# A change to a kernel

A Trainium2 kernel in Tile. Each change is traced through the code before it is run; then its result is given, and at the end why.

## The inputs

From the reference program:

~~~python
D_MODEL = 1024
BATCH = 1
SEQ = 256
DEPTH = 2
N_MIXERS = 2
SB_HEADS = 16
SB_HEAD_DIM = D_MODEL // SB_HEADS
Q_BLOCK = 128
D_RNN = (D_MODEL * 5) // 4
LRU_BLOCKS = 10
LRU_BLOCK_W = D_RNN // LRU_BLOCKS
CONV_W = 4
LRU_C = 8.0
D_FF = ((8 * D_MODEL // 3 + 127) // 128) * 128
N_SUB = 3
MACARON_W = 0.5
EPS = 1e-6
N_SB_LAYERS = (DEPTH + 1) // 2
N_LRU_LAYERS = DEPTH // 2
kernel_name = "hybrid_stickbreak_rglru_macaron_adaln"
_drawn_inputs = setup_inputs
def setup_inputs(seed: int = 0) -> dict:
    key = jax.random.key(seed)
    ks = jax.random.split(key, 24)
    D = D_MODEL
    f32 = jnp.float32
    nrm = lambda k, shape, s: jax.random.normal(k, shape, f32) * s
    x = nrm(ks[0], (BATCH, SEQ, D), 1.0)
    c = nrm(ks[1], (BATCH, D), 1.0)
    mod_w = nrm(ks[2], (DEPTH, D, N_SUB * 3 * D), 0.2 * D ** -0.5)
    mod_b = nrm(ks[3], (DEPTH, N_SUB * 3 * D), 0.05)
    norm_g = 1.0 + nrm(ks[4], (DEPTH, N_SUB, D), 0.02)
    ffn_w_gu = nrm(ks[5], (DEPTH, 2, D, 2 * D_FF), D ** -0.5)
    ffn_w_down = nrm(ks[6], (DEPTH, 2, D_FF, D), D_FF ** -0.5)
    sb_w_qkv = nrm(ks[7], (N_SB_LAYERS, D, 3 * D), D ** -0.5)
    sb_w_o = nrm(ks[8], (N_SB_LAYERS, D, D), D ** -0.5)
    lru_w_in = nrm(ks[9], (N_LRU_LAYERS, D, 2 * D_RNN), D ** -0.5)
    lru_conv_w = nrm(ks[10], (N_LRU_LAYERS, CONV_W, D_RNN), CONV_W ** -0.5)
    lru_conv_b = nrm(ks[11], (N_LRU_LAYERS, D_RNN), 0.02)
    lru_w_r = nrm(ks[12], (N_LRU_LAYERS, LRU_BLOCKS, LRU_BLOCK_W, LRU_BLOCK_W), LRU_BLOCK_W ** -0.5)
    lru_b_r = nrm(ks[13], (N_LRU_LAYERS, D_RNN), 0.1)
    lru_w_i = nrm(ks[14], (N_LRU_LAYERS, LRU_BLOCKS, LRU_BLOCK_W, LRU_BLOCK_W), LRU_BLOCK_W ** -0.5)
    lru_b_i = nrm(ks[15], (N_LRU_LAYERS, D_RNN), 0.1)
    a_c = jax.random.uniform(ks[16], (N_LRU_LAYERS, D_RNN), f32, 0.9, 0.999)
    a0 = a_c ** (1.0 / LRU_C)
    lru_lambda = jnp.log(a0) - jnp.log1p(-a0)
    lru_w_out = nrm(ks[17], (N_LRU_LAYERS, D_RNN, D), D_RNN ** -0.5)
    final_norm_g = 1.0 + nrm(ks[18], (D,), 0.02)
    return {"x": x, "c": c, "mod_w": mod_w, "mod_b": mod_b, "norm_g": norm_g,
            "ffn_w_gu": ffn_w_gu, "ffn_w_down": ffn_w_down,
            "sb_w_qkv": sb_w_qkv, "sb_w_o": sb_w_o,
            "lru_w_in": lru_w_in, "lru_conv_w": lru_conv_w, "lru_conv_b": lru_conv_b,
            "lru_w_r": lru_w_r, "lru_b_r": lru_b_r, "lru_w_i": lru_w_i, "lru_b_i": lru_b_i,
            "lru_lambda": lru_lambda, "lru_w_out": lru_w_out, "final_norm_g": final_norm_g}
def setup_inputs(seed=0):
    import zlib
    import numpy as np
    out = dict(_drawn_inputs(seed))
    spreads = {}
    factors = {'lru_b_r': 8.0, 'lru_b_i': 3.405, 'final_norm_g': 2.909}
    for name, (base, spread) in spreads.items():
        noise = np.random.default_rng([zlib.crc32(name.encode()), seed]).standard_normal(out[name].shape)
        drawn = base * np.exp(spread * noise) if base else spread * noise
        out[name] = __import__('jax').numpy.asarray(drawn.astype(out[name].dtype))
    for name, factor in factors.items():
        out[name] = (out[name] * factor).astype(out[name].dtype)
    return out
~~~

## The kernel

This version passes the check below. Parts that the changes do not touch are left out, as marked.

~~~python
from contextlib import ExitStack
import concourse.bass as bass
import concourse.tile as tile
from concourse import mybir
from concourse._compat import with_exitstack
F32 = mybir.dt.float32
F32R = mybir.dt.float32r
BF16 = mybir.dt.bfloat16
AF = mybir.ActivationFunctionType
ALU = mybir.AluOpType
PSUM = bass.MemoryType.PSUM
P = 128
T = 256
TX = T + 2
D = 1024
KD = D // P
DFF = 2816
NF = DFF // P
DR = 1280
NR = DR // P
NB = NR // 2
S = 384
EPS = 1e-6
NEG = -1e30
LRU_C = 8.0
MAC = 0.5
CH = 2048
HALF = 1024
SQ = 8
NFIRST = 2
LAT0, RATE0, RATE = 950.0, 390.0, 360.0
SMALL = (0, 7)
EARLY, MID, LATE = 4, 4, 18
KICK0, PLAIN = (1, 3, 5, 7), 4
HXPAD, HKPAD, ARPAD = 112, 16, 56
SKIP = 1
KICKS = (2, 3, 7, 9, 11, 15, 19)
OFF_NG = 0
OFF_MB = OFF_NG + 6 * KD
OFF_FG = OFF_MB + 2 * 9 * KD
OFF_CW = OFF_FG + KD
OFF_CB = OFF_CW + 4 * NR
OFF_BR = OFF_CB + NR
OFF_BI = OFF_BR + NR
OFF_LAM = OFF_BI + NR
NPAR = OFF_LAM + NR
NP0 = OFF_MB + 3 * KD
TABLES = {
    "silu": "silu_and_others",
# ... lines 50 to 52 left out
    "exp": "exp_and_others",
    "gelu": "gelu_apprx_tanh_and_others",
}
TABLE_NS = 1283.0
CELL = P
LOOK, MARGIN = 6, 500.0
class Space:
    def __init__(self, name, cells, view, prev=()):
        self.name, self.cells, self.view, self.prev = name, cells, view, prev
        self.queue, self.head, self.live = [], 0, 0
        self.exclusive = False
        self.last = 0.0
        self.free = [0.0] * cells
    def fit(self, n):
        best = None
        for a in range(self.cells - n + 1):
            part = self.free[a : a + n]
            if None in part:
                continue
            t = max(part)
            if best is None or t < best[0]:
                best = (t, a)
        return best
    def drained(self):
        return self.head == len(self.queue) and self.live == 0
class Buf:
    def __init__(self, space=None, n=1, ap=None, name=""):
        self.space, self.n, self.fixed, self.name = space, n, ap, name
        self.at, self.uses, self.hist, self.all, self.users = None, 0, {}, [], []
    def __call__(self):
        return self.fixed if self.fixed is not None else self.space.view(self.at, self.n)
class Op:
    __slots__ = ("eng", "cost", "fn", "deps", "succ", "left", "ready", "allocs", "bufs", "table", "prio", "nominal",
                 "start", "end", "seq", "soft", "lat")
LAT = {"PE": 230.0, "ACT": 210.0, "DVE": 170.0, "DMA": 3500.0, "POOL": 200.0}
START = {"PE": 1170.0, "DVE": 2840.0, "ACT": 1960.0, "DMA": 2300.0}
SAME = {"PE": 0.0, "ACT": 140.0, "DVE": 60.0, "DMA": 0.0, "POOL": 100.0}
class Program:
    def __init__(self):
        self.ops, self.loads = [], {}
        self.pe = 0.0
    def op(self, eng, cost, fn, r=(), w=(), after=(), table=None, lat=None):
        o = Op()
        o.eng, o.cost, o.fn, o.table, o.lat = eng, cost, fn, table, lat
        o.deps, o.succ, o.allocs, o.seq = {}, [], [], len(self.ops)
        o.nominal = self.pe if eng == "PE" else None
        if eng == "PE":
            self.pe += cost
            self.last_pe = o
        bufs = set()
        for acc, write in ((r, False), (w, True)):
            for b in acc:
                b, part = b if isinstance(b, tuple) else (b, None)
                bufs.add(b)
                if write and b.space is not None and not b.hist:
                    o.allocs.append(b)
                    b.space.queue.append(b)
                parts = list(b.hist) if part is None else [part, None]
                for q in parts:
                    h = b.hist.get(q)
                    if h is None:
                        continue
                    if h[0] is not None:
                        o.deps[h[0]] = True
                    if write:
                        for x in h[1]:
                            o.deps.setdefault(x, False)
                if write:
                    if part is None:
                        b.hist = {None: [o, []]}
                    else:
                        b.hist[part] = [o, []]
                else:
                    b.hist.setdefault(part, [None, []])[1].append(o)
        for x in after:
            o.deps.setdefault(x, False)
        o.deps.pop(o, None)
        for b in bufs:
            b.uses += 1
            b.users.append(o)
            if b.space is not None and b.space.exclusive:
                for x in b.all:
                    if x.eng != eng:
                        o.deps[x] = True
                b.all.append(o)
        o.bufs = bufs
        self.ops.append(o)
        return o
    @staticmethod
    def lag(a, b, data):
        if a.eng == b.eng:
            return SAME[a.eng] if data else 0.0
        return (a.lat or LAT[a.eng]) if data else 100.0
    def schedule(self):
# ... lines 147 to 153 left out
        for sp in spaces:
# ... lines 155 to 182 left out
        table = None
# ... lines 184 to 317 left out
        return sorted(order, key=lambda o: o.start)
def c_act(n, psum=False, ptr=0):
    return (51.0 if psum else 93.0) + 0.8333 * n + 93.0 * ptr
def c_dve(n):
    return 68.0 + 1.042 * n
def c_mm(n, passes=3):
    return (432.0 if passes == 4 else 114.0 * passes) * max(n, 256) / 256
def c_dma(n, rate=RATE):
    return n * P * 4 / rate + 20.0
@with_exitstack
def trunk(ctx, tc, xT, cb, par, modw, gu0, gu, wdn, qk, wv, wo, win, wri, wout, out):
    nc = tc.nc
    act, dve, pe, pool, sp = nc.scalar, nc.vector, nc.tensor, nc.gpsimd, nc.sync
    ctx.enter_context(tc.manual_schedule())
    pr = Program()
    const = ctx.enter_context(tc.tile_pool(name="const", bufs=1))
    psum = ctx.enter_context(tc.tile_pool(name="ps", bufs=1, space=PSUM))
    def f32(ap):
        return ap.bitcast(F32)
    def ring(name, n, cols, dt=F32, pl=const, pitch=0):
        if pitch:
            whole = pl.tile([P, n * pitch], dt, tag=name, name=name)
            tiles = [whole[:, i * pitch : i * pitch + cols] for i in range(n)]
        else:
            tiles = [pl.tile([P, cols], dt, tag=f"{name}{i}", name=f"{name}{i}") for i in range(n)]
        return Space(name, n, lambda at, _: tiles[at]), tiles
# ... lines 344 to 349 left out
    const.tile([P, HXPAD], F32, tag="pad0", name="pad0")
    hxr, _ = ring("hx", 20, TX, F32R, pitch=320)
    const.tile([P, HKPAD], F32, tag="pad2", name="pad2")
# ... lines 353 to 362 left out
    xbr, xbt = ring("xb", 2, T + 4)
    phase = {"tiles": None, "stack": None, "now": -1}
    phases = []
    def new_phase(r_cells, f_cells, dts=(F32R, F32)):
        k = len(phases)
        prev = phases[-1]["spaces"] if phases else ()
        ph = {"size": (r_cells, f_cells), "dts": dts}
        def view(which):
            def v(at, n):
                enter(k)
                return phase["tiles"][which][:, at * CELL : (at + n) * CELL]
            return v
        ph["spaces"] = tuple(
            Space(f"ph{k}{n}", c, view(i), prev) for i, (n, c) in enumerate((("r", r_cells), ("f", f_cells))))
        phases.append(ph)
        return ph["spaces"]
    def enter(k):
        if phase["now"] == k:
            return
        assert phase["now"] == k - 1
        if phase["stack"] is not None:
            phase["stack"].close()
        st = ExitStack()
        pl = st.enter_context(tc.tile_pool(name=f"ph{k}", bufs=1, reuse_waits="tile"))
        tiles = []
        for n, c, dt in zip("rf", phases[k]["size"], phases[k]["dts"]):
            tiles.append(pl.tile([P, c * CELL], dt, name=f"arena{n}{k}") if c else None)
        phase.update(tiles=tiles, stack=st, now=k)
    def fixed(name, cols, dt=F32):
        return const.tile([P, cols], dt, tag=name, name=name)
# ... lines 393 to 395 left out
    pars = Buf(ap=fixed("pars", NPAR))
# ... lines 397 to 424 left out
    psp = Buf(ap=fixed("psp", NR))
    def col(off, n=1):
        return pars()[:, off : off + n]
    for l in range(2):
# ... lines 429 to 432 left out
    gbias = Buf(ap=fixed("gbias", KD))
    fixed("pad1", ARPAD)
    def dma(dst, src, n, w, after=(), lat=None, rate=RATE):
        return pr.op("DMA", c_dma(n, rate), lambda: sp.dma_start(dst(), src), w=w, after=after, lat=lat)
    def act_dma(dst, src, r, w, lat=2600.0):
        return pr.op("ACT", 60.0, lambda: act.dma_start(dst(), src), r, w, lat=lat)
    def A(o, i, f, n, r, w, table=None, psum=False, ptr=0, after=(), **kw):
        def fn():
            act.activation(o(), i(), f, **{k: (v() if callable(v) else v) for k, v in kw.items()})
        return pr.op("ACT", c_act(n, psum, ptr), fn, r, w, after, table)
    def V(fn, n, r, w, cost=None, ptr=0):
        return pr.op("DVE", cost or c_dve(n) + 62.0 * ptr, fn, r, w)
    def load(src, n, name, chain=None, size=HALF, plain=0):
        raw = Buf(rawr, name=f"raw_{name}")
        part = None
        if chain is None:
            dma(lambda: raw()[:, :n], src, n, [raw])
        res = []
        for a in range(0, n, size):
            m = min(n - a, size)
            if chain is not None:
                part = a
                chain(lambda a=a, m=m: raw()[:, a : a + m], src[:, a : a + m], m, [(raw, a)])
            if len(res) < plain:
                res.append((raw, part))
                continue
            h, lo = Buf(whr, name=f"wh_{name}"), Buf(wlr, name=f"wl_{name}")
            def fh(h=h, a=a, m=m):
                act.activation(h()[:, :m], raw()[:, a : a + m], AF.Copy)
            def fl(h=h, lo=lo, a=a, m=m):
                dve.tensor_tensor(lo()[:, :m], raw()[:, a : a + m], f32(h()[:, :m]), ALU.subtract)
            pr.op("ACT", c_act(m), fh, [(raw, part)], [h])
            V(fl, m, [(raw, part), h], [lo])
            res.append((h, lo))
        return res
    class Acc:
        def __init__(self, name):
            self.b = Buf(banks, name=name)
            self.started = False
        def group(self, part, o, w, wc, xs, xc, stop, parts=(None,), passes=(0, 1, 2)):
# ... lines 473 to 476 left out
            xh, xl = xs
            def fn():
                seq = ((wh, xh), (wh, xl), (wl, xh))
                for n, i in enumerate(passes):
                    u, v = seq[i]
                    pe.matmul(o(b()), wc(u()), xc(v()), start=start and n == 0, stop=stop and n == len(passes) - 1,
                              skip_group_check=True)
# ... lines 484 to 490 left out
    def group32(acc, part, o, w, wc, x32, xc, n, stop):
        b = acc.b
        start = not acc.started
        acc.started = True
        pr.op("PE", c_mm(n, 4), lambda: pe.matmul(o(b()), wc(w()), xc(x32()), start=start, stop=stop, skip_group_check=True),
              [w, x32] + ([] if start else [(b, "start")]), [(b, part)] + ([(b, "start")] if start else []))
    def group(acc, part, o, w, wc, xs, xc, n, stop, parts=(None,)):
        xs_n[0] = n
        return acc.group(part, o, w, wc, xs, xc, stop, parts)
    def mod_tile(l, s, w, t, after=(), lat=None, rate=RATE, home=None):
        m = mraw[l, s, w]
        raw = home or Buf(modr)
        load_ = dma(raw, modw[l, (s * 3 + w) * KD + t], D, [raw], after, lat, rate)
        def fn():
            dve.scalar_tensor_tensor(raw(), raw(), 1.0, cact(), ALU.mult, ALU.mult, accum_out=m()[:, t : t + 1])
        V(fn, D, [raw, cact], [raw, (m, t)])
        return load_
# ... lines 508 to 510 left out
        rr = [(m, t) for t in range(t0, t0 + n)]
# ... lines 512 to 526 left out
    def add_square(gen, d):
        if d == 0:
            q = ssq[gen] = Buf(ssqr)
            A(q, x[d], AF.Square, T, [x[d]], [q])
            return
        q = Buf(sqr)
        A(q, x[d], AF.Square, T, [x[d]], [q])
        a = ssq[gen]
        if gen == "end" and d >= KD - 2:
            ssq[gen] = (a if isinstance(a, tuple) else (a,)) + (q,)
        else:
            V(lambda: dve.tensor_tensor(a(), a(), q(), ALU.add), T, [q, a], [a])
# ... lines 539 to 549 left out
        A(o, r, AF.Exp, T, [r], [o], table="lnexp", scale=-0.5)
        return o
    def scaled(gen, d):
        gs, sh = mfin[gen + (1,)], mfin[gen + (0,)]
        hi, lo = Buf(hxr), Buf(hxr)
        gcur.setdefault(gen, []).append((hi, lo))
        c = slice(d, d + 1)
        shc = lambda: sh()[:, c].to_broadcast([P, 2])
        A(lambda: hi()[:, T:], shc, AF.Copy, 2, [(sh, d)], [(hi, 1)])
        V(lambda: dve.tensor_tensor(lo()[:, T:], shc(), f32(hi()[:, T:]), ALU.subtract), 2, [(sh, d), (hi, 1)], [(lo, 1)])
        A(lambda: hi()[:, :T], x[d], AF.Copy, T, [x[d], (gs, d)], [(hi, 0)], ptr=1, scale=lambda: gs()[:, c])
        V(lambda: dve.scalar_tensor_tensor(lo()[:, :T], x[d](), gs()[:, c], f32(hi()[:, :T]), ALU.mult, ALU.subtract), T,
          [x[d], (gs, d), (hi, 0)], [(lo, 0)], ptr=1)
    def norm_chunk(gen, d, q, whole=False):
        gs, sh = mfin[gen + (1,)], mfin[gen + (0,)]
        hp, hi, lo = Buf(hpr), Buf(hxr), Buf(hxr)
# ... lines 566 to 576 left out
    def norm(gen, q):
        for d in range(KD):
            norm_chunk(gen, d, q)
        other_copy(gen)
    def other_copy(gen, after=()):
        hi, lo = hcur[gen][0]
        h2, l2 = hkick[gen] = Buf(hkr), Buf(hkr)
        A(h2, lambda: f32(hi()[:, :T]), AF.Copy, T, [hi], [h2], after=after)
        V(lambda: dve.tensor_copy(l2(), f32(lo()[:, :T])), T, [lo, h2], [l2])
    def down(l, s, nxt, srcs, ys, nlast, hook=None, post=None, n32=0, kicks=(0,)):
        accs = [Acc(f"acc_{l}_{s}_{i}") for i in range(5)]
        place = [(accs[d // 2], d % 2) for d in range(7)] + [(accs[4], 0)]
        gate = mfin[l, s, 2]
        n = len(srcs)
        ws = []
        def step(d, k):
            acc, j = place[d]
            y, yc = ys(k)
            o = lambda b: b[:, j * T : (j + 1) * T]
            if k < 2 * n32:
                c0 = (k % 2) * D + d * P
                group32(acc, j, o, ws[k], lambda u: u[:, c0 : c0 + P], y, lambda v: v[:, yc], T, False)
            else:
                group(acc, j, o, ws[k], lambda u: u[:, d * P : (d + 1) * P], y, lambda v: v[:, yc], T, k == 2 * n - 1)
        def residual(d):
            acc, j = place[d]
            def fn():
                dve.scalar_tensor_tensor(x[d](), acc.b()[:, j * T : (j + 1) * T], gate()[:, d : d + 1], x[d](), ALU.mult,
                                         ALU.add)
            V(fn, T, [(acc.b, j), (gate, d), x[d]], [x[d]], ptr=1)
            add_square(nxt, d)
            if nxt != "end":
                scaled(nxt, d)
            else:
                A(x[d], x[d], AF.Copy, T, [x[d], pars], [x[d]], ptr=1, scale=lambda: col(OFF_FG + d))
        for c in range(n):
            if c < n32:
                raw = Buf(rawr)
                dma(raw, srcs[c], CH, [raw])
                ws += [raw, raw]
            else:
                ws += load(srcs[c], CH, f"dn_{l}_{s}_{c}")
            if hook is not None and c < n - nlast - SKIP:
                hook(c)
            if c < n - nlast:
                for d in range(KD):
                    for k in (2 * c, 2 * c + 1):
                        step(d, k)
                        if d == 0 and k == 2 * c and c in kicks:
                            kick_op(*place[d])
            if post is not None:
                post(c)
        for ds in ((0, 1), (2, 3), (4, 5), (6,), (7,)):
            for d in ds:
                for k in range(2 * (n - nlast), 2 * n):
                    step(d, k)
            for d in ds:
                residual(d)
    def up(acc, ws, gen, kick=False):
        for k in range(KD):
            for g in range(2):
                c0 = (k % 4) * 256 + g * P
                h = hkick[gen] if kick and k == 0 and gen in hkick else hcur[gen][k]
                group(acc, (g, 0), lambda b, g=g: b[:, g * T : (g + 1) * T], ws[k // 4],
                      lambda u, c0=c0: u[:, c0 : c0 + P], h, lambda v: v[:, :T], T, k == KD - 1)
    def kick_op(acc, j, key=None):
        b = acc.b
        pr.op("PE", 130.0, lambda: pe.matmul(b()[:, j * T : j * T + 64], zero[:, :P], ident[:, :64], start=False, stop=False,
                                             skip_group_check=True), [(b, "start")], [(b, j if key is None else key)])
    def up_first(gen, ws, scale=(1.0, 1.0)):
        gx = gcur.pop(gen)
        accs = {}
        for i, w in enumerate(ws):
# ... lines 650 to 652 left out
            for k in range(KD):
                for g in range(2):
                    c0 = (k % 4) * 256 + g * P
                    group(accs[i][g], 0, lambda b: b[:, :TX], w[k // 4], lambda u, c0=c0: u[:, c0 : c0 + P], gx[k],
                          lambda v: v, TX, k == KD - 1, parts=(0, 1))
        def evict(i, g):
            b, t, c = accs[i][g].b, Buf(tr), Buf(bcr)
            V(lambda: dve.tensor_scalar(c()[:, :1], b()[:, T : T + 1], scale[g], None, ALU.mult), 1, [b], [c])
            V(lambda: dve.scalar_tensor_tensor(t(), b()[:, :T], scale[g], q(), ALU.mult, ALU.mult), T, [b, q], [t])
            return t, c, lambda: c()[:, :1]
# ... lines 663 to 665 left out
    def swiglu_tile(acc, y):
        b = acc.b
        sg, a = Buf(sgr), Buf(ar)
        A(sg, lambda: b()[:, :T], AF.Silu, T, [(b, (0, 0))], [sg], table="silu", psum=True)
        V(lambda: dve.tensor_tensor(a(), b()[:, T:], sg(), ALU.mult), T, [(b, (1, 0)), sg], [a])
        split(y, a, T)
    def split(y, a, n):
        A(y[0], a, AF.Copy, n, [a], [y[0]])
        V(lambda: dve.tensor_tensor(y[1](), a(), f32(y[0]()), ALU.subtract), n, [a, y[0]], [y[1]])
    def ffn(l, s, nxt, hook):
# ... lines 676 to 678 left out
        else:
            R, _ = new_phase(2 * NF * 2, 0)
        ys = []
        def tile_out():
            ys.append((Buf(R, 2), Buf(R, 2)))
            return ys[-1]
        if j == 0:
# ... lines 686 to 690 left out
            def early(k, w):
                if k == KD:
                    return
                last[:] = [mod_tile(0, 0, w, k, last, LAT0, RATE0, Buf(rows, 8))]
                m, f = mraw[0, 0, w], mfin[0, 0, w]
                mk, fk = (lambda: m()[:, k : k + 1]), (lambda: f()[:, k : k + 1])
                if w == 1:
                    A(fk, mk, AF.Identity, 1, [(m, k), (pars, 0), gb], [(f, k)], ptr=2, scale=lambda: col(goff + k),
                      bias=lambda: gb()[:, k : k + 1])
                else:
                    A(fk, mk, AF.Identity, 1, [(m, k), (pars, 0)], [(f, k)], ptr=1, bias=lambda: col(boff + k))
            def plain_group(acc, g, raw, part, c0):
                b, start = acc.b, g == 0
                acc.started = True
                pr.op("PE", c_mm(T, 4), lambda: pe.matmul(b()[:, g * T : (g + 1) * T], raw()[:, c0 : c0 + P], h0(),
                                                          start=start, stop=False, skip_group_check=True),
                      [(raw, part), h0] + ([] if start else [(b, "start")]),
                      [(b, (g, 0))] + ([(b, "start")] if start else []))
            xq, xq_parts = Buf(F, 14, name="xq"), (range(1, 2), range(2, 4), range(4, KD))
            def normed(ks):
                d0, n = ks[0], len(ks)
                V(lambda: dve.tensor_tensor(
                    (xq()[:, (d0 - 1) * T : (d0 - 1 + n) * T]).rearrange("p (d t) -> p d t", d=n),
                    xall[:, d0 * T : (d0 + n) * T].rearrange("p (d t) -> p d t", d=n),
                    q().unsqueeze(1).to_broadcast([P, n, T]), ALU.mult), n * T, [x[d] for d in ks] + [q], [(xq, d0)])
            def first_chunk(k):
                part = [ks[0] for ks in xq_parts if k in ks][0]
                gs, sh = mfin[0, 0, 1], mfin[0, 0, 0]
                hp, hi, lo = Buf(hpr), Buf(hxr), Buf(hxr)
                hcur.setdefault((0, 0), []).append((hi, lo))
                xk = lambda: (xq()[:, (k - 1) * T : k * T])
                for o in (lambda: hi()[:, :T], hp):
                    A(o, xk, AF.Identity, T, [(xq, part), (gs, k), (sh, k)], [hp if o is hp else hi], ptr=2,
                      scale=lambda: gs()[:, k : k + 1], bias=lambda: sh()[:, k : k + 1])
                V(lambda: dve.tensor_tensor(lo()[:, :T], hp(), f32(hi()[:, :T]), ALU.subtract), T, [hp, hi], [lo])
            early(0, 1)
            early(0, 0)
            for k in range(KD):
# ... lines 729 to 738 left out
                done = [0]
                def chain(dst, src, n, w):
                    chained(dst, src, n, w, RATE0)
                    done[0] += n
                    if done[0] % HALF == 0:
                        early(k + 1, 2 - done[0] // HALF)
# ... lines 745 to 756 left out
            R, _ = new_phase(2 * NF * 2, 0)
# ... lines 758 to 762 left out
            def first_out(g, gr, gc, u, ur, uc):
                sg, a = Buf(sgr), Buf(ar)
                A(sg, g, AF.Silu, T, [g, gr], [sg], table="silu", ptr=1, bias=gc)
                V(lambda: dve.scalar_tensor_tensor(a(), u(), uc(), sg(), ALU.add, ALU.mult), T, [u, ur, sg], [a], ptr=1)
                split(tile_out(), a, T)
# ... lines 768 to 776 left out
    def attention(l, s, nxt, hook):
        R, F = new_phase(88, 24)
        A(lam, lambda: col(OFF_LAM, NR), AF.Abs, NR, [pars], [lam], after=[pr.last_pe])
        A(lam, lam, AF.Exp, NR, [lam], [lam], table="lnexp", scale=-1.0)
        A(lam, lam, AF.Ln, NR, [lam], [lam], table="lnexp", bias=1.0)
# ... lines 782 to 786 left out
        def v_load(fp):
            vs[fp] = (Acc(f"v{fp}"), load(wv[fp], CH, f"v{fp}"))
        def v_mm(fp):
            acc, w = vs[fp]
            b = acc.b
            for k in range(KD):
                for tb in range(2):
# ... lines 794 to 797 left out
                    acc.started = True
                    def fn(start=start, k=k, tb=tb, hh=hh, hl=hl, wh=wh, wl=wl, c0=c0, b=b):
                        o = b()[:, tb * T : (tb + 1) * T]
                        for n, (u, v) in enumerate(((hh, wh), (hh, wl), (hl, wh))):
                            pe.matmul(o, u()[:, tb * P : (tb + 1) * P], v()[:, c0 : c0 + 256], start=start and n == 0,
                                      stop=k == KD - 1 and n == 2, skip_group_check=True)
                    pr.op("PE", c_mm(T), fn, [wh, wl, hh, hl] + ([] if start else [(b, "start")]),
                          [(b, tb)] + ([(b, "start")] if start else []))
        def v_out(fp):
            acc, _ = vs[fp]
            b = acc.b
            y = Buf(R, 4, name=f"vh{fp}"), Buf(R, 4, name=f"vl{fp}")
            rd = [(b, 0), (b, 1)]
            A(y[0], b, AF.Copy, 512, rd, [y[0]], psum=True)
            V(lambda: dve.tensor_tensor(y[1](), b(), f32(y[0]()), ALU.subtract), 512, rd + [y[0]], [y[1]])
            vs[fp] = y
        def q_load(f):
            return load(qk[f], CH, f"qk{f}")
        def q_proj(f):
# ... lines 817 to 819 left out
            if f < NFIRST:
                def put(g, t, rd, c):
                    cols = slice(g * T, (g + 1) * T)
                    A(lambda: y[0]()[:, cols], t, AF.Identity, T, [t, rd], [(y[0], g)], ptr=1, bias=c)
                    V(lambda: dve.scalar_tensor_tensor(y[1]()[:, cols], t(), c(), f32(y[0]()[:, cols]), ALU.add,
                                                       ALU.subtract), T, [t, rd, (y[0], g)], [(y[1], g)])
# ... lines 826 to 829 left out
            up(acc, q_load(f), (l, s), True)
            def put2(g, scale):
                b, rd = acc.b, (acc.b, (g, 0))
                cols = slice(g * T, (g + 1) * T)
                A(lambda: y[0]()[:, cols], lambda: b()[:, cols], AF.Copy, T, [rd], [(y[0], g)], psum=True, scale=scale)
                V(lambda: dve.scalar_tensor_tensor(y[1]()[:, cols], b()[:, cols], scale, f32(y[0]()[:, cols]), ALU.mult,
                                                   ALU.subtract), T, [rd, (y[0], g)], [(y[1], g)])
# ... lines 837 to 839 left out
        BL = (slice(0, T), slice(T, S))
        def blk(ap, i):
            return ap.rearrange("p (e s) -> p e s", e=2)[:, :, BL[i]]
        def hd(ap, e):
            return ap[:, e * S : (e + 1) * S]
        def scores(fs):
            ops = []
            for f in fs:
                qh, ql = qs.pop(f)
                zs[f] = Buf(banks), Buf(banks)
                def masked(b):
                    def fn():
                        diag = b().rearrange("p (e t) -> p e t", e=2)[:, :, :P]
                        pe.matmul(diag, ident, mask.rearrange("p (e t) -> p e t", e=2), start=True, stop=False,
                                  skip_group_check=True)
                    pr.op("PE", c_mm(T, 1), fn, [], [b])
                def products(zb=zs[f], qh=qh, ql=ql):
                    for i, (kc, qc) in enumerate(((slice(T, T + P), slice(0, T)), (slice(T + P, 2 * T), slice(P, T)))):
                        for n, (v, w) in enumerate(((qh, qh), (qh, ql), (ql, qh))):
                            for e in range(2):
                                rows = slice(e * 64, (e + 1) * 64)
                                pe.matmul(zb[e]()[:, BL[i]], v()[rows, kc], w()[rows, qc], start=False,
                                          stop=i == 1 and n == 2, skip_group_check=True)
# ... lines 863 to 865 left out
            def whole():
                for fn, _, _ in ops:
                    fn()
# ... lines 869 to 871 left out
        def softplus(f):
            u = Buf(F, 6, name=f"u{f}")
            for e in range(2):
                A(lambda e=e: hd(u(), e), lambda b=zs[f][e]: b()[:, :S], AF.Abs, S, [zs[f][e]], [(u, e)], psum=True)
            A(u, u, AF.Exp, W2, [u], [u], table="lnexp", scale=-1.0)
            A(u, u, AF.Ln, W2, [u], [u], table="lnexp", bias=1.0)
            for e in range(2):
                V(lambda e=e, b=zs[f][e]: dve.scalar_tensor_tensor(hd(u(), e), b()[:, :S], 0.0, hd(u(), e), ALU.max, ALU.add),
                  S, [zs[f][e], (u, e)], [(u, e)])
            y = ws_[f] = Buf(R, 6, name=f"sh{f}"), Buf(R, 6, name=f"sl{f}")
            split(y, u, W2)
        def sums(f):
            sp_ = ws_.pop(f)
            w = Buf(F, 6, name=f"w{f}")
            def head(e):
                b = zs[f][e]
                def fn():
                    for q in sp_:
                        pe.matmul(b()[:, :S], ntri, hd(q(), e), start=False, stop=False, skip_group_check=True)
                    for j, q in enumerate(sp_):
                        pe.matmul(b()[:, P:T], none_, hd(q(), e)[:, T:], start=False, stop=j == 1, skip_group_check=True)
                pr.op("PE", c_mm(S, 2) + c_mm(P, 2), fn, list(sp_), [b])
                A(lambda: hd(w(), e), lambda: b()[:, :S], AF.Exp, S, [b], [(w, e)], table="lnexp", psum=True)
# ... lines 895 to 899 left out
        def values(f):
            wh, wl = os_.pop(f)
            vh, vl = vs[f // 2]
            b = Buf(banks)
            def fn():
                for tb in range(2):
                    vc = slice(tb * T + (f % 2) * P, tb * T + (f % 2 + 1) * P)
                    o = b() if tb == 0 else b().rearrange("p (e t) -> p e t", e=2)[:, :, P:]
                    for i, (u, v) in enumerate(((vh, wh), (vh, wl), (vl, wh))):
                        pe.matmul(o, u()[:, vc], blk(v(), tb), start=tb == 0 and i == 0, stop=i == 2,
                                  skip_group_check=True)
# ... lines 911 to 918 left out
        def v_proj(fp):
            v_load(fp)
            v_mm(fp)
            v_out(fp)
        def q(f):
            hook(f)
            q_proj(f)
# ... lines 926 to 950 left out
        v_proj(3)
        values(4)
        sums(6)
        values(5)
        sums(7)
        def tail(c):
            if c == 1:
                values(6)
                values(7)
        down(l, s, nxt, [wo[:, 2 * c : 2 * c + 2, :].rearrange("p k d -> p (k d)") for c in range(4)],
             lambda k: (os_[k], slice(0, T)), 2, lambda c: hook(8 + c), tail, kicks=(1,))
    def rglru(l, s, nxt):
        N32 = 1
        R, F = new_phase(8 * (NB - N32), 86)
        xc, rr, th, gt, sig, wg, firsts = {}, {}, {}, {}, [], {}, []
        def of(t, n):
            return t[n // 2], n % 2, slice((n % 2) * T, (n % 2 + 1) * T)
        def conv(n, evict):
            xb = Buf(xbr)
            evict(n % 2, xb)
            if n % 2 == 0:
                xc[n // 2] = Buf(F, 4)
            c, e, cs = of(xc, n)
            V(lambda: dve.tensor_scalar(c()[:, cs], xb()[:, 1 : 1 + T], col(OFF_CW + n), col(OFF_CB + n), ALU.mult,
                                        ALU.add), T, [xb, pars], [(c, e)], ptr=2)
            for tap in range(1, 4):
                V(lambda tap=tap: dve.scalar_tensor_tensor(c()[:, cs], xb()[:, 1 + tap : 1 + tap + T],
                                                           col(OFF_CW + tap * NR + n), c()[:, cs], ALU.mult, ALU.add), T,
                  [xb, pars, (c, e)], [(c, e)], ptr=1)
        def gates(n):
            acc = Acc(f"ri{n}")
            if n % 4 == 0:
                m = min(4, NR - n)
                w = wg[n // 4] = Buf(modr)
                dma(lambda: w()[:, : m * 256], wri[:, n : n + m].rearrange("p n c -> p (n c)"), m * 256, [w])
            w = wg[n // 4]
            c, e, cs = of(xc, n)
            if e == 0:
                rr[n // 2], th[n // 2] = Buf(F, 4), Buf(F, 4)
            r, t = rr[n // 2], th[n // 2]
            for g in range(2):
                c0 = (n % 4) * 256 + g * P
                b, start = acc.b, g == 0
                pr.op("PE", c_mm(T, 4), lambda g=g, c0=c0, start=start: pe.matmul(
                    b()[:, g * T : (g + 1) * T], w()[:, c0 : c0 + P], c()[:, cs], start=start, stop=True,
                    skip_group_check=True), [w, (c, e)] + ([] if start else [(b, "start")]),
                    [(b, g)] + ([(b, "start")] if start else []))
            i = Buf(sgr)
            sig.append(A(lambda: r()[:, cs], lambda: b()[:, :T], AF.Sigmoid, T, [(b, 0), pars], [(r, e)], table="sig",
                         psum=True, ptr=1, bias=lambda: col(OFF_BR + n)))
            sig.append(A(i, lambda: b()[:, T:], AF.Sigmoid, T, [(b, 1), pars], [i], table="sig", psum=True, ptr=1,
                         bias=lambda: col(OFF_BI + n)))
            sig.append(A(lambda: t()[:, cs], lambda: r()[:, cs], AF.Tanh, T, [(r, e), psp], [(t, e)], table="sig", ptr=1,
                         scale=lambda: psp()[:, n : n + 1]))
            V(lambda: dve.tensor_tensor(c()[:, cs], c()[:, cs], i(), ALU.mult), T, [(c, e), i], [(c, e)])
        def xb_proj(n2):
            if n2 == 0:
                firsts.append(up_first((l, s), [load(win[1, i], CH, f"xb{i}") for i in range(NFIRST)]))
            if n2 < NFIRST:
                ts = next(firsts[0])
                def evict(e, xb):
                    t, rd, c = ts[e]
                    A(lambda: xb()[:, 4:], t, AF.Identity, T, [t, rd], [xb], ptr=1, bias=c)
            else:
                acc = Acc(f"xb{n2}")
                up(acc, load(win[1, n2], CH, f"xb{n2}"), (l, s), True)
                def evict(e, xb):
                    A(lambda: xb()[:, 4:], lambda: acc.b()[:, e * T : (e + 1) * T], AF.Copy, T, [(acc.b, (e, 0))], [xb],
                      psum=True)
            for e in range(2):
                conv(2 * n2 + e, evict)
        def gate_proj(n2):
            acc = Acc(f"gt{n2}")
            up(acc, load(win[0, n2], CH, f"gt{n2}"), (l, s), True)
            b = acc.b
            g = gt[n2] = Buf(F, 4)
            A(g, b, AF.Copy, 2 * T, [(b, (0, 0)), (b, (1, 0))], [g], psum=True)
        for n2 in range(NB):
            xb_proj(n2)
            if n2 >= 2:
                gates(2 * n2 - 4)
                gates(2 * n2 - 3)
        gate_proj(0)
        for n in range(6, NR):
            gates(n)
        exps, sqs, ys = [], [], []
        def decay(n2):
            r, t, q = rr[n2], th[n2], Buf(F, 4)
            for e in range(2):
                n, cs = 2 * n2 + e, slice(e * T, (e + 1) * T)
                exps.append(A(lambda cs=cs: r()[:, cs], lambda cs=cs: r()[:, cs], AF.Exp, T, [(r, e), nsp], [(r, e)],
                              table="exp", ptr=1, scale=lambda n=n: nsp()[:, n : n + 1], after=sig))
            A(q, r, AF.Square, 2 * T, [(r, 0), (r, 1)], [q])
            tt = [(t, 0), (t, 1)]
            V(lambda: dve.scalar_tensor_tensor(t(), q(), 1.0, t(), ALU.add, ALU.mult), 2 * T, [q] + tt, tt)
        def scan(n2):
            r, t, c = rr[n2], th[n2], xc[n2]
            tt, cc = [(t, 0), (t, 1)], [(c, 0), (c, 1)]
            sqs.append(A(t, t, AF.Sqrt, 2 * T, tt, tt, table="sqrt", after=exps))
            V(lambda: dve.tensor_tensor(c(), c(), t(), ALU.mult), 2 * T, cc + tt, cc)
            for e in range(2):
                cs = slice(e * T, (e + 1) * T)
                V(lambda cs=cs: dve.tensor_tensor_scan(t()[:, cs], r()[:, cs], c()[:, cs], 0.0, ALU.mult, ALU.add), T,
                  [(c, e), (r, e)], [(t, e)])
        def output(n2):
            g, t = gt[n2], th[n2]
            A(g, g, AF.Gelu_apprx_tanh, 2 * T, [g], [g], table="gelu", after=sqs)
            tt = [(t, 0), (t, 1)]
            V(lambda: dve.tensor_tensor(t(), t(), g(), ALU.mult), 2 * T, tt + [g], tt)
            if n2 < N32:
                y = t
            else:
                y = Buf(R, 4), Buf(R, 4)
                A(y[0], t, AF.Copy, 2 * T, tt, [y[0]])
                V(lambda: dve.tensor_tensor(y[1](), t(), f32(y[0]()), ALU.subtract), 2 * T, tt + [y[0]], [y[1]])
            for e in range(2):
                ys.append((y, slice(e * T, (e + 1) * T)))
        for n2 in range(NB):
            decay(n2)
        for n2 in range(NB):
            scan(n2)
        for n2 in range(1, NB):
            gate_proj(n2)
        for n2 in range(NB):
            output(n2)
        down(l, s, nxt, [wout[:, 2 * c : 2 * c + 2, :].rearrange("p k d -> p (k d)") for c in range(NB)],
             lambda k: ys[k], 2, n32=N32, kicks=(N32,))
    def final():
        q = rstd("end")
        def put(d0, n, queue):
            o = xall[:, d0 * T : (d0 + n) * T].rearrange("p (d t) -> p d t", d=n)
            xs = x[d0 : d0 + n]
            V(lambda: dve.tensor_tensor(o, o, q().unsqueeze(1).to_broadcast([P, n, T]), ALU.mult), n * T, xs + [q], xs)
            if queue == "SP":
                pr.op("DMA", c_dma(n * T), lambda: sp.dma_start(out[:, d0 : d0 + n, :], o), xs, [])
            else:
                act_dma(lambda: out[:, d0 : d0 + n, :], o, xs, [])
        for d0, n, queue in ((0, 1, "SP"), (1, 1, "ACT"), (2, 2, "SP"), (4, 2, "ACT"), (6, 1, "SP"), (7, 1, "ACT")):
            put(d0, n, queue)
    last = []
    def chained(dst, src, n, w, rate=RATE):
        last[:] = [dma(dst, src, n, w, last, LAT0, rate)]
    spare = Buf(banks)
    def warm(n, after=()):
        def fn():
            for _ in range(n):
                pe.matmul(spare()[:, :T], zero[:, :P], zero, start=True, stop=True, skip_group_check=True)
        pr.op("PE", n * 109.0, fn, [], [spare], after)
    def first_loads(F):
        c, b, halves = Buf(modr), [Buf(banks), Buf(banks)], []
        act_dma(lambda: pars()[:, :NP0], par[:, :NP0], [], [(pars, 0)])
        last[:] = [pr.op("DMA", 1000.0, lambda: sp.dma_start(c()[:1, :], cb), [], [c], last, lat=-900.0)]
        warm(EARLY)
        for h in range(2):
            cs = slice(h * 512, (h + 1) * 512)
            pr.op("PE", 1870.0, lambda h=h, cs=cs: pe.matmul(b[h]()[:, :], ones[:1, :], c()[:1, cs], start=True, stop=True),
                  [c], [b[h]])
            halves.append(A(lambda cs=cs: cact()[:, cs], b[h], AF.Silu, 512, [b[h]], [(cact, h)], table="silu", psum=True))
        warm(MID, [pr.last_pe])
        V(lambda: dve.scalar_tensor_tensor(gbias(), col(OFF_MB + KD, KD), 1.0, col(OFF_NG, KD), ALU.add, ALU.mult), KD,
          [(pars, 0)], [gbias])
        pairs = []
        for h, scalar_ in enumerate(((0,), (2, 3))):
            d = 4 * h
            o = xall[:, d * T : (d + 4) * T].rearrange("p (d t) -> p d t", d=4)
            chained(lambda o=o: o, xT[:, d : d + 4, :], 4 * T, x[d : d + 4], RATE0)
            sq = Buf(F, 8)
            vector_ = [i for i in range(4) if i not in scalar_]
            i0, i1 = vector_[0] * T, (vector_[-1] + 1) * T
            xs = lambda a, b, d=d: xall[:, d * T + a : d * T + b]
            V(lambda sq=sq, i0=i0, i1=i1, xs=xs: dve.tensor_tensor(sq()[:, i0:i1], xs(i0, i1), xs(i0, i1), ALU.mult),
              i1 - i0, [x[d + i] for i in vector_], [(sq, "V")])
            for i in scalar_:
                A(lambda sq=sq, i=i: sq()[:, i * T : (i + 1) * T], x[d + i], AF.Square, T, [x[d + i]], [(sq, i)],
                  after=[halves[h]])
            p = Buf(F, 4)
            V(lambda sq=sq, p=p: dve.tensor_tensor(p(), sq()[:, : 2 * T], sq()[:, 2 * T :], ALU.add), 2 * T,
              [(sq, "V")] + [(sq, i) for i in scalar_], [p])
            pairs += [(p, slice(0, T)), (p, slice(T, 2 * T))]
        ssq[0, 0] = tuple(pairs)
    parts = [(0, 0, 2), (0, 1, 1), (0, 1, 0), (0, 1, 2), (0, 2, 1), (0, 2, 0), (0, 2, 2)]
    parts += [(1, i, w) for i in range(3) for w in (1, 0, 2)]
    todo = [(key, t) for key in parts for t in range(KD)]
    rate = {0: (1.5, SQ, 30), 1: (1.5, 0, 9), 2: (1.3, 0, 32), 3: (1.3, 0, 32)}
    due = {0: 24, 1: 48, 2: 72, 3: len(todo)}
    def hook(ph):
        r, lo, hi = rate[ph]
        done = [0.0]
        def fn(pos):
            if pos < lo:
                return
            done[0] += r * (pos - done[1] if len(done) > 1 else 1)
            done[1:] = [pos]
            while todo and (done[0] >= 1.0 or (pos >= hi and len(parts) * KD - len(todo) < due[ph])):
                done[0] -= 1.0
                key, t = todo.pop(0)
                mod_tile(*key, t, after=[pr.last_pe])
                if t == KD - 1:
                    mod_final(*key)
        return fn
    ffn(0, 0, (0, 1), hook(0))
    attention(0, 1, (0, 2), hook(1))
    ffn(0, 2, (1, 0), hook(2))
    ffn(1, 0, (1, 1), hook(3))
    rglru(1, 1, (1, 2))
    assert not todo
    ffn(1, 2, "end", lambda f: None)
    final()
    order = pr.schedule()
    for o in order:
        for t in pr.loads.get(o, []):
            act.preload_act_table_set(TABLES[t])
        o.fn()
    phase["stack"].close()
def _layout(i):
    import numpy as np
    def cols(v):
        return np.asarray(v).reshape(-1, P).T
    c = np.ascontiguousarray
    a = {}
    a["xT"] = c(i["x"].reshape(T, KD, P).transpose(2, 1, 0))
    a["cb"] = c(i["c"].reshape(1, D))
    a["par"] = c(np.concatenate(
        [cols(i[n]) for n in ("norm_g", "mod_b", "final_norm_g", "lru_conv_w", "lru_conv_b", "lru_b_r", "lru_b_i",
                              "lru_lambda")], axis=1))
# ... lines 1176 to 1190 left out
_INS = ["xT", "cb", "par", "modw", "gu0", "gu", "wdn", "qk", "wv", "wo", "win", "wri", "wout"]
def kernel(**inputs):
# ... lines 1193 to 1198 left out
    for name in _INS:
        a = laid[name]
        arrays[f"in_{name}"] = a
        args.append(nc.dram_tensor(f"in_{name}", a.shape, mybir.dt.from_np(a.dtype), kind="ExternalInput").ap())
    args.append(nc.dram_tensor("out_0", (P, KD, T), F32, kind="ExternalOutput").ap())
# ... lines 1204 to 1209 left out
~~~

## The check

Each version is built for the chip and then run in the instruction-level simulator with its race detector on. The run must end, and the outputs must be finite and agree with the reference within bounds. A version can fail by a data race, a semaphore race, a deadlock, NaN or inf, wrong values, a read of memory that it has not written, or a refusal by the build. The simulator fills memory that was never written with NaN and refuses most reads of bytes that still belong to an earlier tile. Tile gives a tile its slot at its first write; tiles of one tag take their slots in the order in which the code first writes them, while other ready work may be reordered; a deadlock over slots is found when the kernel is built.

## Change 1, to the kernel above

~~~diff
--- before.py
+++ after.py
@@ -85,7 +85,7 @@
     __slots__ = ("eng", "cost", "fn", "deps", "succ", "left", "ready", "allocs", "bufs", "table", "prio", "nominal",
                  "start", "end", "seq", "soft", "lat")
 LAT = {"PE": 230.0, "ACT": 210.0, "DVE": 170.0, "DMA": 3500.0, "POOL": 200.0}
-START = {"PE": 1170.0, "DVE": 2840.0, "ACT": 1960.0, "DMA": 2300.0}
+START = {"PE": 1170.0, "DVE": 2840.0, "ACT": 1960.0, "DMA": 2900.0}
 SAME = {"PE": 0.0, "ACT": 140.0, "DVE": 60.0, "DMA": 0.0, "POOL": 100.0}
 class Program:
     def __init__(self):
@@ -960,23 +960,36 @@
         down(l, s, nxt, [wo[:, 2 * c : 2 * c + 2, :].rearrange("p k d -> p (k d)") for c in range(4)],
              lambda k: (os_[k], slice(0, T)), 2, lambda c: hook(8 + c), tail, kicks=(1,))
     def rglru(l, s, nxt):
-        N32 = 1
-        R, F = new_phase(8 * (NB - N32), 86)
+        N32 = 0
+        KEEP, TAPACT, SQACT = 2, False, (2, 3, 4)
+        R, F = new_phase(8 * (NB - N32), 86 - 4 * KEEP)
         xc, rr, th, gt, sig, wg, firsts = {}, {}, {}, {}, [], {}, []
         def of(t, n):
             return t[n // 2], n % 2, slice((n % 2) * T, (n % 2 + 1) * T)
-        def conv(n, evict):
-            xb = Buf(xbr)
-            evict(n % 2, xb)
+        def conv(n, evict=None, acc=None):
             if n % 2 == 0:
                 xc[n // 2] = Buf(F, 4)
             c, e, cs = of(xc, n)
-            V(lambda: dve.tensor_scalar(c()[:, cs], xb()[:, 1 : 1 + T], col(OFF_CW + n), col(OFF_CB + n), ALU.mult,
-                                        ALU.add), T, [xb, pars], [(c, e)], ptr=2)
-            for tap in range(1, 4):
-                V(lambda tap=tap: dve.scalar_tensor_tensor(c()[:, cs], xb()[:, 1 + tap : 1 + tap + T],
-                                                           col(OFF_CW + tap * NR + n), c()[:, cs], ALU.mult, ALU.add), T,
-                  [xb, pars, (c, e)], [(c, e)], ptr=1)
+            if acc is None:
+                xb = Buf(xbr)
+                evict(n % 2, xb)
+                src, rd, own = (lambda a, m: xb()[:, 4 - a : 4 - a + m]), [xb], True
+            else:
+                b, o = acc.b, (n % 2) * T
+                src, rd, own = (lambda a, m: b()[:, o : o + m]), [(b, (n % 2, 0))], False
+            if TAPACT or acc is not None:
+                A(lambda: c()[:, cs], lambda: src(0, T), AF.Identity, T, rd + [pars], [(c, e)], ptr=2, psum=acc is not None,
+                  scale=lambda: col(OFF_CW + 3 * NR + n), bias=lambda: col(OFF_CB + n))
+            else:
+                V(lambda: dve.tensor_scalar(c()[:, cs], src(0, T), col(OFF_CW + 3 * NR + n), col(OFF_CB + n), ALU.mult,
+                                            ALU.add), T, rd + [pars], [(c, e)], ptr=2)
+            for tap in range(3):
+                back = 3 - tap
+                z = 0 if own else back
+                def fn(tap=tap, back=back, z=z):
+                    u = c()[:, e * T + z : (e + 1) * T]
+                    dve.scalar_tensor_tensor(u, src(back, T - z), col(OFF_CW + tap * NR + n), u, ALU.mult, ALU.add)
+                V(fn, T, rd + [pars, (c, e)], [(c, e)], ptr=1)
         def gates(n):
             acc = Acc(f"ri{n}")
             if n % 4 == 0:
@@ -1011,27 +1024,29 @@
                 def evict(e, xb):
                     t, rd, c = ts[e]
                     A(lambda: xb()[:, 4:], t, AF.Identity, T, [t, rd], [xb], ptr=1, bias=c)
+                for e in range(2):
+                    conv(2 * n2 + e, evict)
             else:
                 acc = Acc(f"xb{n2}")
                 up(acc, load(win[1, n2], CH, f"xb{n2}"), (l, s), True)
-                def evict(e, xb):
-                    A(lambda: xb()[:, 4:], lambda: acc.b()[:, e * T : (e + 1) * T], AF.Copy, T, [(acc.b, (e, 0))], [xb],
-                      psum=True)
-            for e in range(2):
-                conv(2 * n2 + e, evict)
+                for e in range(2):
+                    conv(2 * n2 + e, acc=acc)
         def gate_proj(n2):
             acc = Acc(f"gt{n2}")
             up(acc, load(win[0, n2], CH, f"gt{n2}"), (l, s), True)
             b = acc.b
+            if n2 >= NB - KEEP:
+                gt[n2] = b
+                return
             g = gt[n2] = Buf(F, 4)
             A(g, b, AF.Copy, 2 * T, [(b, (0, 0)), (b, (1, 0))], [g], psum=True)
         for n2 in range(NB):
             xb_proj(n2)
-            if n2 >= 2:
-                gates(2 * n2 - 4)
-                gates(2 * n2 - 3)
+            if n2 >= 3:
+                gates(2 * n2 - 6)
+                gates(2 * n2 - 5)
         gate_proj(0)
-        for n in range(6, NR):
+        for n in range(4, NR):
             gates(n)
         exps, sqs, ys = [], [], []
         def decay(n2):
@@ -1040,7 +1055,10 @@
                 n, cs = 2 * n2 + e, slice(e * T, (e + 1) * T)
                 exps.append(A(lambda cs=cs: r()[:, cs], lambda cs=cs: r()[:, cs], AF.Exp, T, [(r, e), nsp], [(r, e)],
                               table="exp", ptr=1, scale=lambda n=n: nsp()[:, n : n + 1], after=sig))
-            A(q, r, AF.Square, 2 * T, [(r, 0), (r, 1)], [q])
+            if n2 in SQACT:
+                A(q, r, AF.Square, 2 * T, [(r, 0), (r, 1)], [q])
+            else:
+                V(lambda: dve.tensor_tensor(q(), r(), r(), ALU.mult), 2 * T, [(r, 0), (r, 1)], [q])
             tt = [(t, 0), (t, 1)]
             V(lambda: dve.scalar_tensor_tensor(t(), q(), 1.0, t(), ALU.add, ALU.mult), 2 * T, [q] + tt, tt)
         def scan(n2):
@@ -1051,12 +1069,18 @@
             for e in range(2):
                 cs = slice(e * T, (e + 1) * T)
                 V(lambda cs=cs: dve.tensor_tensor_scan(t()[:, cs], r()[:, cs], c()[:, cs], 0.0, ALU.mult, ALU.add), T,
-                  [(c, e), (r, e)], [(t, e)])
+                  [(c, e), (r, e)], [(t, e)], 600.0)
         def output(n2):
             g, t = gt[n2], th[n2]
-            A(g, g, AF.Gelu_apprx_tanh, 2 * T, [g], [g], table="gelu", after=sqs)
             tt = [(t, 0), (t, 1)]
-            V(lambda: dve.tensor_tensor(t(), t(), g(), ALU.mult), 2 * T, tt + [g], tt)
+            if n2 >= NB - KEEP:
+                b, g = g, rr[n2]
+                rg = [(g, 0), (g, 1)]
+                A(g, b, AF.Gelu_apprx_tanh, 2 * T, [(b, (0, 0)), (b, (1, 0))], rg, table="gelu", psum=True, after=sqs)
+            else:
+                rg = [g]
+                A(g, g, AF.Gelu_apprx_tanh, 2 * T, [g], [g], table="gelu", after=sqs)
+            V(lambda: dve.tensor_tensor(t(), t(), g(), ALU.mult), 2 * T, tt + rg, tt)
             if n2 < N32:
                 y = t
             else:
@@ -1098,8 +1122,8 @@
         pr.op("PE", n * 109.0, fn, [], [spare], after)
     def first_loads(F):
         c, b, halves = Buf(modr), [Buf(banks), Buf(banks)], []
-        act_dma(lambda: pars()[:, :NP0], par[:, :NP0], [], [(pars, 0)])
-        last[:] = [pr.op("DMA", 1000.0, lambda: sp.dma_start(c()[:1, :], cb), [], [c], last, lat=-900.0)]
+        act_dma(lambda: c()[:1, :], cb, [], [c], 300.0)
+        act_dma(lambda: pars()[:, :NP0], par[:, :NP0], [], [(pars, 0)], 4800.0)
         warm(EARLY)
         for h in range(2):
             cs = slice(h * 512, (h + 1) * 512)
@@ -1107,8 +1131,6 @@
                   [c], [b[h]])
             halves.append(A(lambda cs=cs: cact()[:, cs], b[h], AF.Silu, 512, [b[h]], [(cact, h)], table="silu", psum=True))
         warm(MID, [pr.last_pe])
-        V(lambda: dve.scalar_tensor_tensor(gbias(), col(OFF_MB + KD, KD), 1.0, col(OFF_NG, KD), ALU.add, ALU.mult), KD,
-          [(pars, 0)], [gbias])
         pairs = []
         for h, scalar_ in enumerate(((0,), (2, 3))):
             d = 4 * h
@@ -1126,12 +1148,19 @@
             p = Buf(F, 4)
             V(lambda sq=sq, p=p: dve.tensor_tensor(p(), sq()[:, : 2 * T], sq()[:, 2 * T :], ALU.add), 2 * T,
               [(sq, "V")] + [(sq, i) for i in scalar_], [p])
-            pairs += [(p, slice(0, T)), (p, slice(T, 2 * T))]
+            if h == 0:
+                pairs += [(p, slice(0, T)), (p, slice(T, 2 * T))]
+            else:
+                one = Buf(F, 2)
+                fold = V(lambda p=p: dve.tensor_tensor(one(), p()[:, :T], p()[:, T:], ALU.add), T, [p], [one])
+                pairs.append((one, slice(0, T)))
         ssq[0, 0] = tuple(pairs)
+        pr.op("DVE", 80.0, lambda: dve.scalar_tensor_tensor(gbias(), col(OFF_MB + KD, KD), 1.0, col(OFF_NG, KD), ALU.add,
+                                                            ALU.mult), [(pars, 0)], [gbias], [fold])
     parts = [(0, 0, 2), (0, 1, 1), (0, 1, 0), (0, 1, 2), (0, 2, 1), (0, 2, 0), (0, 2, 2)]
     parts += [(1, i, w) for i in range(3) for w in (1, 0, 2)]
     todo = [(key, t) for key in parts for t in range(KD)]
-    rate = {0: (1.5, SQ, 30), 1: (1.5, 0, 9), 2: (1.3, 0, 32), 3: (1.3, 0, 32)}
+    rate = {0: (1.25, SQ, 30), 1: (1.5, 0, 8), 2: (1.3, 0, 32), 3: (1.3, 0, 32)}
     due = {0: 24, 1: 48, 2: 72, 3: len(todo)}
     def hook(ph):
         r, lo, hi = rate[ph]
~~~

### Trace

**Step 1. Hunks in order.**
- `START["DMA"]`: an estimate in the scheduler.
- `N32 = 0`, `KEEP = 2`: arena R goes from 32 to 40 cells, arena F from 86 to 78.
- `conv`: either reads `xb` as before, or reads a PSUM accumulator directly; tap 3 now comes first.
- `gate_proj`: n2 = 3 and 4 leave their result in a PSUM bank.
- `gates` is called later: from n2 = 3, and the remainder from 4.
- `decay`: squares for n2 = 0, 1 move to the DVE. `scan` gets a cost of 600.
- `output`: the kept gates go from PSUM into `rr[n2]`.
- `first_loads`: `cb` comes through the ACT queue, `gbias` is computed later, and one partial sum is folded into `one`, a new F buffer.
- Phase 0 rate goes from 1.5 to 1.25; phase 1 `hi` goes from 9 to 8.

**Step 2. Convolution indices.** For `own`, `src(a, m)` is `xb[:, 4-a : 4-a+m]`. Tap 3 uses a=0: `xb[4:260]`; the old form `1 + tap` also gave 4. Taps 0, 1, 2 have back 3, 2, 1 and start at 1, 2, 3, as before. The four leading columns are still not written by `evict`, so their contents are as before.

For PSUM with tap 0, e = 1: z = 3, `u = c[:, 259:512]`, 253 columns; `src(3, 253)` is `b[:, 256:509]`. So output t takes x[t-3] for t ≥ 3, and t < 3 receives nothing, which equals the zero pad. Tap 2: `c[:, 257:512]` against `b[:, 256:511]`. Widths agree. Tap 3 writes the whole 256 columns with the bias before any accumulation. The arithmetic is the same sum in another order.

**Step 3. Closures and operands in `conv`.** Could `src` capture the wrong iteration? `b`, `o`, `c`, `e`, `cs` are locals of one `conv` call, and `tap`, `back`, `z` are bound as defaults. The ACT instruction reads fp32 PSUM with [P,1] scale and bias, as `early` does from SBUF. The DVE instruction has `src` from PSUM and `u` from SBUF; the Trainium skill allows at most one tensor input from PSUM, and the pointer scalar does not count. Legal.

**Step 4. Ordering on the xb bank.** The read key `(b, (n % 2, 0))` is the key `up` writes with `group(acc, (g, 0), ...)`, and the old `evict` used the same. ACT and DVE both read the bank: could e=0's DVE taps meet e=1's ACT read? If `banks` is exclusive, `if x.eng != eng: o.deps[x] = True` orders them; the flag's setting is not printed. Independently, manual ordering still leaves synchronisation to Tile, which serialises a same-bank pair of two engines. c's own chain is ordered by `[(c, e)]`.

**Step 5. Gates coverage.** n2=3 gives gates 0, 1; n2=4 gives 2, 3; then `range(4, NR)` gives 4 to 9. All ten run once. Weights load at n = 0, 4, 8, each before its users, and every `xc` is written by then.

**Step 6. Arena space.** Total cells: 32+86 = 118, then 40+78 = 118; both types are 4 bytes, so the SBUF size is unchanged. R: five pairs of 4+4 cells = 40, exactly the arena, and all are the same size. F: xc, rr, th take 3·20 = 60; gt0 64; q0, q1, q2 bring 76; q3 waits for a `q` which the DVE frees. gt1 and gt2 come after the q's: 60+12 = 72 at most, even with nothing of xc released. No block waits on something behind it in the queue.

**Step 7. Kept banks.** gt3 and gt4 stay in banks until the Gelu. Behind them `down` needs five accumulators: 5+2 = 7 of the 8 banks, if `banks` has the whole of PSUM. The Gelu waits on `sqs`, which depends only on DVE and ACT work from gates earlier in the queue, not on `down`'s banks. No cycle appears.

**Step 8. `output` for n2 = 3, 4.** `b, g = g, rr[n2]`: b is the bank, g the SBUF buffer. Does the Gelu overwrite r while a scan reads it? The write list `[(g, 0), (g, 1)]` collects readers `(r, e)` of `scan` and `q`, and `after=sqs` adds more. `rr` stays live because its use count includes this op. The bank view is 512 columns, matching 2T. The product then reads g and t, one SBUF pair.

**Step 9. `N32 = 0`.** In `down`, `k < 2 * n32` is never true, so all k take `group` with tuple `y`; `output` always builds tuples. `kicks=(0,)` follows `step(0, 0)`, which starts the bank; the default for other `down` calls is also (0,). The kick multiplies by `zero`, adding nothing.

**Step 10. First loads.** `c()[:1, :]` is written by `act_dma` with w=[c], and the matmuls list `[c]`; the dependency remains. `last` is now empty at the first `chained`, which yields simply no predecessor. Latency arguments affect only estimates. `gbias` is written in `first_loads` after `fold`, which h=1 defines; `early(0, 1)`, which takes `gb`, is traced later than the printed block suggests, though the call itself is unprinted.

`one` is 2 cells, 256 columns, holding `p[:T] + p[T:]`, so the total sum of squares is preserved. `ssq[0, 0]` has three pairs instead of four; `rstd` is partly left out, but the "end" tuple already has three entries and this one had four, so a fixed length is not indicated. F's size in phase 0 is not printed; `sq` buffers die at `p`, and xq's 14 cells come only after the sums are used.

**Step 11. Modulation schedule.** Is (0,1,0) finished before `scaled` in phase 0's `down`? 24 tiles are needed. At 1.25·(pos−7) that is pos 27 (25.0). If ffn's unprinted offset is NF = 22, that is before the last ones of the 11 chunks.

Phase 1: 24 more are needed, 48 total. Attention's `hook(8 + c)` runs for c < 4−2−1 = 1, so pos 8 is reached. With `hi` = 8 the forced branch can fire there and would pop whatever is still missing to 48, before any residual. The old `hi` = 9 would not have fired at pos 8, so now a shortfall from the lower rate would be made up.

Phases 2 and 3: at most 80 remain. At 1.3 per position from position 2 on, a last position of 32 gives 40+40 = 80, and more beyond; pos 32 forces the rest. If phase 1's positions end at 8, the old version's 48 needed phase 0 to reach pos 31 (36+13 = 49). The exact last position is unprinted, leaving a small margin of doubt at `assert not todo`.

**Step 12. DVE square and scan cost.** `tensor_tensor(q, r, r)` reads both parts after their Exp ops. 600.0 falls on `cost`. Both are sound.

**Step 13. Weighing.** No printed line leads to a fault. The riskiest new access is the convolution's DVE read of the PSUM accumulator at shifted columns; `u = c()[:, e * T + z : (e + 1) * T]` paired with `src(back, T - z)` and the key `(b, (n % 2, 0))` closes it. Remaining doubt lies in the hook positions and `rstd`. The forecast is that the version passes.

Verdict before the run: it passes the check (chance of passing: 86 in 100).

### Result

The version passed the check. It also gave the right result on a Trainium2 chip.

## Why change 1 passed

A near version read memory that it had not written, or went out of bounds:

~~~text
RuntimeError: Attempt to read data for sbuf tensor mf020_166 (id: 80) accessed memory that's uninitialized
~~~

From that version to this one:

~~~diff
--- before.py
+++ after.py
@@ -1161,5 +1161,5 @@
     parts += [(1, i, w) for i in range(3) for w in (1, 0, 2)]
     todo = [(key, t) for key in parts for t in range(KD)]
-    rate = {0: (1.2, SQ, 30), 1: (1.5, 0, 9), 2: (1.3, 0, 32), 3: (1.3, 0, 32)}
+    rate = {0: (1.25, SQ, 30), 1: (1.5, 0, 8), 2: (1.3, 0, 32), 3: (1.3, 0, 32)}
     due = {0: 24, 1: 48, 2: 72, 3: len(todo)}
     def hook(ph):
~~~

The place that could break is the pacing of the modulation tiles. `parts` makes (0,2,0) the sixth key, so 48 tiles must be popped before attention's `down` uses `mfin[0,2,0]` in `scaled`.

Attention's last hook call is `hook(8 + c)` with `c < n - nlast - SKIP`, that is c < 4 − 2 − 1 = 1, hence position 8. With (1.5, 0, 8) the clause `pos >= hi` holds there, so whatever is still missing to `due[1]` = 48 would be popped, and the pop with t = 7 calls `mod_final(0, 2, 0)`. All of this comes before any residual.

The near version had hi 9, which position 8 never meets, so only the rates counted. Phase 1 gives 13 (1.5·9 = 13.5, if its first hook position is 0), so phase 0 had to give 35. At 1.2 that needs position 37 (1.2·30 = 36); at 1.5, with hi 9, position 31 was enough (36). The message names `mf020_166`, likely `mfin[0,2,0]`, read before any write.

The rule comes from the code: an op takes its dependencies from writes already recorded, so `mod_final` must be recorded before `scaled`. The message confirms it. Hi 8 closes this whatever phase 0's unprinted last position; 1.25 with hi 9 would have needed position 35 (1.25·28 = 35), and whether phase 0 reaches it is not shown.

The trace in hindsight. Step 11 looked at the deciding place: `hi` = 8 would make up at position 8 whatever is missing to 48, while 9 would not.

One false step, step 10: "though the call itself is unprinted". `early(0, 1)` is printed in `ffn`; the call of `first_loads` is what is left out.

Step 11's first sum holds on recount (36+13 = 49). Its 22 offset was a guess. Step 13 put the PSUM convolution read first, while the near version's fault lay in hook pacing, which it left only as a doubt.

Steps 4, 7 and 10 rest on left-out lines: the exclusive flag, the bank count, `rstd` and phase 0's F size. The pass settles these and `assert not todo` for this version.

To carry over. When a change alters how fast queued producers are issued, compute the last position the pacing hook really receives, and check that the forced catch-up threshold is at or below it and its target covers the next consumer.
